# A change to a kernel

A Trainium2 kernel in raw Bass. Each change is traced through the code before it is run; then its result is given, and at the end why.

## The inputs

From the reference program:

~~~python
D_MODEL = 1024
BATCH = 1
SEQ = 512
DEPTH = 2
GRID_W = 64
CTX_LEN = 256
HEAD_DIM = 64
MIX_W = D_MODEL
Q_BLOCK = 128
ROPE_THETA = 10000.0
DIFF_HEADS = MIX_W // 2 // (2 * HEAD_DIM)
DIFF_QK = DIFF_HEADS * 2 * HEAD_DIM
DIFF_V = DIFF_HEADS * 2 * HEAD_DIM
GQA_HEADS = MIX_W // 2 // HEAD_DIM
GQA_KV_HEADS = max(1, GQA_HEADS // 4)
GQA_GROUP = GQA_HEADS // GQA_KV_HEADS
GQA_Q = GQA_HEADS * HEAD_DIM
GQA_KV_W = GQA_KV_HEADS * HEAD_DIM
AB_Q = DIFF_QK + GQA_Q
AB_KV = DIFF_QK + DIFF_V + 2 * GQA_KV_W
AB_OUT = DIFF_V + GQA_Q
WINDOW = 128
WIN_HEADS = MIX_W // 2 // HEAD_DIM
WIN_KV_HEADS = max(1, WIN_HEADS // 4)
WIN_GROUP = WIN_HEADS // WIN_KV_HEADS
WIN_Q = WIN_HEADS * HEAD_DIM
WIN_KV_W = WIN_KV_HEADS * HEAD_DIM
NA_HEADS = MIX_W // 2 // HEAD_DIM
NA_W = NA_HEADS * HEAD_DIM
NA_ROWS_MAX = 8
NA_COLS = 16
CD_Q = WIN_Q + NA_W
CD_KV = 2 * WIN_KV_W + 2 * NA_W
CD_OUT = WIN_Q + NA_W
N_GROUPS = 4
EXPERTS_PER_GROUP = 8
TOP_K_IN_GROUP = 2
MOE_BLOCK = 128
def setup_inputs(seed=0):
    out = dict(first_inputs(seed))
    for name, value in second_inputs(seed + 1).items():
        if name != "x":
            out[name + "_2"] = value
    return out
def setup_inputs(seed=0):
    import zlib
    import numpy as np
    out = dict(_drawn_inputs(seed))
    spreads = {}
    factors = {'mod_b': 3.254,
     'diff_lambda': 5.607,
     'diff_subln_g': 8.0,
     'gqa_qk_g': 24.886,
     'win_sink': 59.336,
     'na_rpb': 64.0,
     'moe_b_group': 28.322,
     'moe_b_router': 21.578,
     'b_alpha_2': 2.874,
     'gla_norm_g_2': 6.053,
     'b_gate_2': 8.0,
     'post_mix_g_2': 3.43,
     'pre_ffn_g_2': 3.343,
     'post_ffn_g_2': 50.572,
     'ff_conv_b_2': 4.932}
    for name, (base, spread) in spreads.items():
        noise = np.random.default_rng([zlib.crc32(name.encode()), seed]).standard_normal(out[name].shape)
        drawn = base * np.exp(spread * noise) if base else spread * noise
        out[name] = jnp.asarray(drawn.astype(out[name].dtype))
    for name, factor in factors.items():
        out[name] = (out[name] * factor).astype(out[name].dtype)
    return out
~~~

## The kernel

This version passes the check below. Parts that the changes do not touch are left out, as marked.

~~~python
from contextlib import ExitStack
import math
import numpy as np
import concourse.bass as bass
from concourse import mybir
F32 = mybir.dt.float32
I32 = mybir.dt.int32
ALU = mybir.AluOpType
ACT = mybir.ActivationFunctionType
AX = mybir.AxisListType
ds = bass.ds
P = 128
D = 1024
C = D // P
LAT, CTX = 512, 256
TOK = LAT + CTX
NLAT, NCTX = LAT // P, CTX // P
NTILE = NLAT + NCTX
DEPTH = 2
HD = 64
# ... lines 21 to 25 left out
NE = NG * EPG
# ... lines 27 to 33 left out
class Steps:
    def __init__(self, eng, sem):
        self.eng, self.sem, self.n = eng, sem, 0
    def __call__(self, ins):
        self.n += 1
        ins.then_inc(self.sem, 1)
        self.eng.wait_ge(self.sem, self.n)
    def settle(self):
        self.n += 1
        self.eng.sem_inc(self.sem, 1)
        self.eng.wait_ge(self.sem, self.n)
    def restart(self):
        self.eng.sem_clear(self.sem)
        self.n = 0
class Phase:
    POOL = 52
    FIRST = 150
    count = 0
    def __init__(self, nc):
        self.nc, self.stack = nc, ExitStack()
# ... lines 54 to 62 left out
    def sb(self, name, shape, dt=F32):
        return self.stack.enter_context(self.nc.sbuf_tensor(f"{name}_{Phase.count}", shape, dt))
    def ps(self, name, shape, dt=F32):
        return self.stack.enter_context(self.nc.psum_tensor(f"{name}_{Phase.count}", shape, dt))
    def sem(self, name):
        s = self.stack.enter_context(self.nc.semaphore(f"{name}_{Phase.count}", num=self.base + self.used))
        self.used += 1
        assert self.used <= Phase.POOL
        return s
# ... lines 72 to 75 left out
    def clear_other_pool(self, sp):
        if not self.first:
            sp.sem_clear(range(self.other, self.other + Phase.POOL))
# ... lines 79 to 85 left out
def projection_phase(nc, g, l, srcs, qT, kT, V, na_bias, share):
# ... lines 87 to 118 left out
    with Phase(nc) as ph:
# ... lines 120 to 140 left out
        lrow = None if first_l else ph.sb("lrow", [P, 2, D])
# ... lines 142 to 163 left out
        else:
            zeroed, table_in, padded, back_in, flipped, kept = (ph.sem(n) for n in ("zeroed", "table_in", "padded", "back_in", "flipped", "kept"))
            gate_in, lrow_in, lcol_in, lcol_turned = ph.sems("gate_in"), ph.sem("lrow_in"), ph.sem("lcol_in"), ph.sem("lcol_turned")
            weighted, var_ready, root_ready, norm_ready, n_ready, h_made, h_stored = (
                ph.sem(n) for n in ("weighted", "var_ready", "root_ready", "norm_ready", "n_ready", "h_made", "h_stored"))
# ... lines 169 to 177 left out
        def rows(t, j=0):
# ... lines 179 to 190 left out
        def _(sp):
            ph.clear_other_pool(sp)
            def load_row(t):
                if first_l:
                    src = srcs[0][tile(t), :] if t < NLAT else srcs[1][tile(t - NLAT), :]
                    sp.dma_start(rows(t), src).then_inc(row_in[t], 16)
                    return
                for j, src in enumerate((g["y"][tile(t), :], g["y"][tile(t + NTILE), :], g["h_mid"][tile(t), :])):
                    sp.dma_start(rows(t, j), src).then_inc(mid_in[t] if j == 2 else row_in[t], 16)
# ... lines 200 to 229 left out
            if not first_l:
# ... lines 231 to 233 left out
                for i, x in enumerate((g["ln_g"], g["ln_b"])):
                    sp.dma_start(lrow[:, i], x[0, 1:2, :].broadcast_to([P, D])).then_inc(lrow_in, 16)
# ... lines 236 to 248 left out
            if not first_l:
                sp.wait_ge(zeroed, 1)
                sp.dma_start(pad[:, PAD:PAD + NC], g["na_rpb"][0].rearrange("h r k -> (h r) k")).then_inc(table_in, 16)
                sp.wait_ge(table_in, 16)
                sp.dma_start(g["rpb_pad"], pad[:]).then_inc(padded, 16)
                sp.wait_ge(padded, 16)
            for n in range(N):
# ... lines 256 to 268 left out
                for t in rows_after(n - 1):
                    sp.wait_ge(h_made, t + 1)
                    sp.dma_start(g["h"][tile(t), :], rows(t)).then_inc(h_stored, 16)
# ... lines 272 to 284 left out
        def _(pe):
            def turn_rows(t):
# ... lines 287 to 291 left out
                else:
                    pe.wait_ge(n_ready, t + 2 if t else 1)
# ... lines 294 to 297 left out
                for k in range(C):
                    if not first_l and t == 0 and k == C // 2:
                        pe.wait_ge(n_ready, 2)
# ... lines 301 to 314 left out
            def turn_cols(dl):
                pe.wait_ge(added, 6 * dl + 2)
                for i in range(4):
                    strip = slice(32 * i, 32 * i + 2)
# ... lines 319 to 403 left out
        def _(act):
# ... lines 405 to 410 left out
            def weigh(t):
                if t < NTILE:
                    act.wait_ge(row_in[t], 32)
                    act.activation(rows(t), rows(t), ACT.Copy, scale=share[:, t, 0:1]).then_inc(weighted, 1)
            def norm(t):
# ... lines 416 to 419 left out
                for part in halves:
                    act.activation(rows(t)[:, part], rows(t)[:, part], ACT.Identity, scale=mv[:, t % 2, 3:4], bias=mv[:, t % 2, 4:5]).then_inc(n_ready, 1)
# ... lines 422 to 515 left out
        def _(dve):
            step = Steps(dve, order)
            dve.memset(eps[:], RMS_EPS if first_l else LN_EPS).then_inc(eps_set, 1)
            def gather(t):
                if t < NTILE:
                    dve.wait_ge(weighted, t + 1)
                    step(dve.scalar_tensor_tensor(out=rows(t), in0=rows(t, 1), scalar=share[:, t, 1:2], in1=rows(t), op0=ALU.mult, op1=ALU.add))
# ... lines 523 to 536 left out
            def complete(t):
                if t == 0:
                    dve.wait_ge(lrow_in, 32)
                dve.wait_ge(n_ready, t + 2)
                dve.wait_ge(turned, 2 * t + 2)
                step(dve.tensor_tensor(rows(t), rows(t), lrow[:, 0], ALU.mult))
                dve.tensor_tensor(rows(t), rows(t), lrow[:, 1], ALU.add).then_inc(h_made, 1)
# ... lines 544 to 564 left out
            def add_bias(j):
                dve.wait_ge(pieced, j + 1)
                for s in range(4):
                    strip = slice(32 * s, 32 * s + 2)
# ... lines 569 to 645 left out
def attention_phase(nc, g, l, srcs, qT, kT, V, logits, na_bias, early, turned_rows, gates):
    diff = 4 if l == 0 else 0
    last_l = l == DEPTH - 1
    total = NLAT if last_l else NTILE
# ... lines 650 to 692 left out
    with Phase(nc) as ph:
# ... lines 694 to 697 left out
        late_rows = ph.sb("late_rows", [P, total - (FRONT if diff else 0), C, P])
# ... lines 699 to 706 left out
        lrow = ph.sb("lrow", [P, 2, D])
# ... lines 708 to 710 left out
        o_late = ph.sb("o_late", [P, total - 3, 512]) if diff else None
# ... lines 712 to 715 left out
        ss = ph.sb("ss", [P, total, 4]) if diff else None
# ... lines 717 to 727 left out
        ss_ready, ss_root, o_ready, d_turned, d_moved, mixed, x_used = (
            ph.sem(n) for n in ("ss_ready", "ss_root", "o_ready", "d_turned", "d_moved", "mixed", "x_used"))
# ... lines 730 to 736 stand in the diff
        def oT(n):
            if not diff:
# ... lines 739 to 757 left out
        def _(sp):
# ... lines 759 to 776 left out
            for v in range(nv):
                for j, m in enumerate((2, 3, 4)):
                    sp.dma_start(mrow[:, v, j], g["mods"][l, v:v + 1, m * D:(m + 1) * D].broadcast_to([P, D])).then_inc(const_in, 16)
            sp.dma_start(lrow[:, 0], g["ln_g"][l, 0:1, :].broadcast_to([P, D])).then_inc(const_in, 16)
            sp.dma_start(lrow[:, 1], g["ln_b"][l, 0:1, :].broadcast_to([P, D])).then_inc(const_in, 16)
            sp.wait_ge(weighed, round_no(U, 0))
            for dst, name in ((gates.count, "count"), (gates.token, "token"), (gates.ones, "ones"), (gates.earlier, "earlier")):
                sp.dma_start(dst, g[name]).then_inc(table_in, 16)
            load_gate(sp, g, l, 0, 0)
            load_down(sp, g, l, 0, 0)
            load_gate(sp, g, l, 1, EPG, (0,) if diff else (0, 1))
            if not diff:
                load_down(sp, g, l, 1, EPG)
# ... lines 790 to 796 stand in the diff
                    sp.wait_ge(d_turned, 3)
                    load_gate(sp, g, l, 1, EPG, (1,))
                if diff and n == FRONT - 1:
                    sp.wait_ge(mixed, 2 * FRONT)
                    load_down(sp, g, l, 1, EPG)
                if n + 2 < total:
# ... lines 803 to 805 left out
            sp.wait_ge(h_stored, 16 * total)
            sp.wait_ge(f_stored, 16 * total)
            sp.wait_ge(first_in, 32 if diff else 64)
        @block.gpsimd
        def _(pool):
            step = Steps(pool, order_p)
            def rows(v, i):
                if i == 0:
                    step(pool.tensor_scalar(mrow[:, v, 2], mrow[:, v, 2], 1.0, None, ALU.add))
                elif i == 1:
                    step(pool.tensor_tensor(r[:], lrow[:, 1], mrow[:, v, 2], ALU.mult))
                elif i == 2:
                    step(pool.tensor_tensor(mrow[:, v, 1], mrow[:, v, 1], r[:], ALU.add))
                else:
                    pool.tensor_tensor(mrow[:, v, 2], mrow[:, v, 2], lrow[:, 0], ALU.mult).then_inc(rows_made, 1)
            for u in range(U):
# ... lines 822 to 827 left out
                if 16 <= u < 16 + 8 * nv and u % 2 == 0:
                    rows((u - 16) // 8, (u - 16) // 2 % 4)
            pool.wait_ge(table_in, 64)
            count, token, tie, rank_at = gates.count, gates.token, gates.tie[0:NE], gates.rank_at[0:NE]
            step(pool.tensor_copy(key[:, 0:NE], count[0:NE, 0:NE]))
# ... lines 833 to 839 left out
            step(pool.tensor_scalar(group[:], group[:], 0.0, None, ALU.is_equal))
# ... lines 841 to 843 left out
            step(pool.tensor_copy(rank_at, count[0:NE, 0:NE]))
            q4 = (NE - SLOTS) // 4
            quarters = rank_at[:, SLOTS:SLOTS + 4 * q4].rearrange("p (j q) -> p q j", q=4)
            for q, (sign, first_rank) in enumerate(((1.0, 0), (1.0, 2 * q4), (-1.0, 2 * q4 - 1), (1.0, 3 * q4))):
                for w0, w1, j0 in ((0, LATER, q4 - LATER), (LATER, q4, 0)):
                    step(pool.tensor_scalar(quarters[:, q, w0:w1], count[0:NE, 0:w1 - w0], sign, float(SLOTS + first_rank + sign * j0),
                                            ALU.mult, ALU.add))
            step(pool.tensor_scalar(gates.strip, token[:, 0:1], float(UNIT), -float(STRIPS), ALU.is_ge, ALU.add))
            for s in range(2, STRIPS):
                step(pool.tensor_scalar(gates.m[:, 0, 8:9], token[:, 0:1], float(s * UNIT), None, ALU.is_ge))
                step(pool.tensor_tensor(gates.strip, gates.strip, gates.m[:, 0, 8:9], ALU.add))
            for k in range(2):
# ... lines 856 to 865 stand in the diff
                if u >= U:
                    return
                n, p = where(u)
                if u >= 2:
                    pe.wait_ge(shifted if last_l else e_ready, u - 1)
                def product(b, piece):
                    at, k0, w = piece
                    rows = slice(b * HD, (b + 1) * HD)
                    return pe.matmul(pS[u % 2][:, at:at + w], qT[rows, p, tile(n)], kT[rows, k_chunk(p), k0:k0 + w], start=True, stop=True)
# ... lines 875 to 892 left out
            def turn(u, k):
# ... lines 894 to 903 left out
                for j, (i, b) in enumerate(turns(u)[4 * k:4 * k + 4]):
# ... lines 905 to 945 left out
            def route(n):
                if n:
                    pe.wait_ge(logged, n)
# ... lines 949 to 996 left out
        def _(act):
# ... lines 998 to 1047 left out
            if diff:
                act.wait_ge(ss_ready, total)
# ... lines 1050 to 1069 left out
        def _(dve):
# ... lines 1071 to 1183 left out
            def choose(n):
                m, tmp, x, oh = gates.m[:, n], gates.tmp, gates.x, gates.oh
                def first_max(src, n_src, m_at, out, op1=None):
                    step(dve.tensor_reduce(m[:, m_at:m_at + 1], src, AX.X, ALU.max))
                    step(dve.scalar_tensor_tensor(out=tmp[:, 0:n_src], in0=src, scalar=m[:, m_at:m_at + 1], in1=gates.down[:, 0:n_src],
                                                  op0=ALU.is_equal, op1=ALU.mult))
                    step(dve.tensor_reduce(m[:, 8:9], tmp[:, 0:n_src], AX.X, ALU.max))
                    if op1 is None:
                        step(dve.tensor_scalar(out, tmp[:, 0:n_src], m[:, 8:9], None, ALU.is_equal))
                    else:
                        step(dve.tensor_scalar(out, tmp[:, 0:n_src], m[:, 8:9], -1.0, ALU.is_equal, op1))
                if n == 0:
                    dve.wait_ge(prepared, 1)
                dve.wait_ge(routed, n + 1)
                dve.tensor_tensor(logits[:, n, :], pO[:, 36 * n:36 * n + 36], rb[:], ALU.add).then_inc(logged, 1)
                dve.wait_ge(logged, n + 1)
                first_max(logits[:, n, 0:NG], NG, 0, gates.og, ALU.add)
                step(dve.scalar_tensor_tensor(out=x.rearrange("p (a b) -> p a b", a=NG),
                                              in0=gates.og.rearrange("p (a o) -> p a o", o=1).broadcast_to([P, NG, EPG]), scalar=-NEG,
                                              in1=logits[:, n, NG:36].rearrange("p (a b) -> p a b", a=NG), op0=ALU.mult, op1=ALU.add))
# ... lines 1204 to 1207 left out
                step(dve.tensor_tensor(gates.upto[:, n + 1], gates.upto[:, n], gates.both[:, n], ALU.add))
            for n in range(total):
                v = side(n)[0]
# ... lines 1211 to 1218 stand in the diff
                add_rows(n, 1)
                dve.bn_aggr(mv[:, 0:2], bn[:]).then_inc(var_ready, 1)
                scale_o(n + 2)
                dve.wait_ge(root_ready, n + 1)
                step(dve.reciprocal(mv[:, 3:4], mv[:, 2:3]))
                for half in range(2):
                    x = columns(half)
                    dve.tensor_scalar(r[:, x], r[:, x], mv[:, 0:1], mv[:, 3:4], ALU.subtract, ALU.mult).then_inc(n_ready, 1)
                    dve.wait_ge(n_ready, 2 * n + half + 1)
                    if n and half == 0:
                        dve.wait_ge(f_turned, 2 * n)
# ... lines 1230 to 1237 stand in the diff
    step(dve.bn_stats(bn[:, 1, :], r[:, 512:1024]))
    dve.bn_aggr(mv[:, 0:2], bn[:]).then_inc(var_ready, 1)
    dve.wait_ge(root_ready, n + 1)
    step(dve.reciprocal(mv[:, 3:4], mv[:, 2:3]))
    step(dve.tensor_scalar(f[:], r[:], mv[:, 0:1], mv[:, 3:4], ALU.subtract, ALU.mult))
    step(dve.tensor_tensor(f[:], f[:], lrow[:, 0], ALU.mult))
BIG = 1 << 20
UNIT = 32
STRIPS = P // UNIT
# ... lines 1247 to 1253 stand in the diff
    return NE + 2 * nt * P // UNIT
def loads_before(l, i):
# ... lines 1256 to 1259 left out
class Gates:
    def __init__(self, flat, nt):
        self.flat, self.at = flat, 0
        self.xg = self.take(2, D // STRIPS)
        self.xT = self.take(C, UNIT)
        self.kept = self.at
        self.count, self.ones, self.earlier = (self.take(P) for _ in range(3))
        self.token, self.row1, self.strip = self.take(NTILE), self.take(2 * nt), self.take(1)
        self.down, self.x, self.tmp, self.og = self.take(NE), self.take(NE), self.take(NE), self.take(NG)
        self.oh, self.both, self.upto = self.take(2, nt, NE), self.take(nt, NE), self.take(nt + 1, NE)
        self.m = self.take(nt, 12)
        self.tie, self.rank_at = self.take(NE + 1), self.take(NE)
    def units_only(self):
        self.at = self.kept
# ... lines 1274 to 1283 left out
def load_gate(sp, g, l, i, e, parts=(0, 1)):
    b = i % SLOTS
    for j in parts:
        name = ("moe_w1", "moe_w3")[j]
        sp.dma_start(slot_of(g, "w13", b)[:, j], g[name][l, ds(e, 1)].rearrange("a (p k) n -> p (a k) n", p=P)).then_inc(g["w13_in"][b], 16)
# ... lines 1289 to 1300 stand in the diff
        integer = ph.sb("integer", [P, 2 * nt], I32)
        item = ph.sb("item", [P, 2 * nt])
        place = ph.sb("place", [P, 2 * nt])
        slot = ph.sb("slot", [P, 2 * nt, UNIT])
        at = ph.sb("at", [P, 2 * nt, NU])
        four = ph.sb("four", [UNIT, STRIPS, UNIT])
# ... lines 1307 to 1312 left out
        table = ph.sb("table", [UNIT, 2, NU])
        empty = ph.sb("empty", [UNIT, NU])
        second_half = ph.sb("second_half", [UNIT, NU])
        pC = ph.ps("pC", [P, 512])
        pR = ph.ps("pR", [P, 512])
        pL = ph.ps("pL", [P, 512])
        pV = ph.ps("pV", [P, 512])
        pG = ph.ps("pG", [P, 512])
# ... lines 1321 to 1334 stand in the diff
            for i in (2, 3):
                load_gate(sp, g, l, i, i * EPG)
                if i == 2:
# ... lines 1338 to 1341 left out
            act.activation(m[:, :, 4:8], m[:, :, 4:8], ACT.Exp).then_inc(exp_out, 1)
            act.wait_ge(exp_in, 2)
            act.activation(m[:, :, 9:10], m[:, :, 9:10], ACT.Exp).then_inc(exp_out, 1)
        @block.gpsimd
# ... lines 1346 to 1354 stand in the diff
                for _ in range(n):
                    pe.matmul(pW[:, 0:P], ident[:], ident[:], start=True, stop=True)
            pe.matmul(pC[0:NE, 0:NE], gates.ones[:, 0:NE], gates.upto[:, nt], start=True, stop=True)
            pe.matmul(pC[0:NE, NE:NE + 1], gates.upto[:, nt], gates.ones[:, 0:1], start=True, stop=True).then_inc(counted, 1)
            pe.matmul(pR[:, 0:nt * NE], gates.ones, gates.upto[:, 0:nt].rearrange("p a n -> p (a n)"), start=True, stop=False)
            pe.matmul(pR[:, 0:nt * NE], gates.earlier, gates.both.rearrange("p a n -> p (a n)"), start=False, stop=False)
            keep_busy(BUSY["listed"])
            pe.wait_ge(listed, 1)
            pe.matmul(pL[:, 0:2 * NE], gates.ones[0:NE, :], listing[:, 0:2].rearrange("p a n -> p (a n)"), start=True, stop=True).then_inc(placed, 1)
            keep_busy(BUSY["begun"])
            pe.wait_ge(begun, 1)
            pe.matmul(pR[:, 0:nt * NE].rearrange("p (a n) -> p a n", n=NE), gates.ones[0:NE, :],
                      listing[:, 2:3].broadcast_to([NE, nt, NE]), start=False, stop=True).then_inc(spread, 1)
# ... lines 1368 to 1377 stand in the diff
            pe.wait_ge(four_made, 1)
            pe.wait_ge(tabled, 1)
            pe.matmul(pG[:, 0:2 * NU], four[:].rearrange("p a n -> p (a n)"), table[:].rearrange("p a n -> p (a n)"), start=True, stop=True).then_inc(copied, 1)
        @block.vector
        def _(dve):
            step = Steps(dve, order)
            dve.tensor_tensor(m[:, :, 4:8], logits[:, 0:nt, 0:NG], m[:, :, 0:1].broadcast_to([P, nt, NG]), ALU.subtract).then_inc(exp_in, 1)
            dve.tensor_tensor(m[:, :, 9:10], m[:, :, 2:3], m[:, :, 1:2], ALU.subtract).then_inc(exp_in, 1)
            dve.memset(gather_at[:, NU:NU + 3], BIG)
# ... lines 1387 to 1393 left out
            dve.tensor_scalar(listing[:, 0], gates.rank_at[0:NE], by_count[:], need[:], ALU.is_equal, ALU.mult)
            dve.tensor_scalar(listing[:, 1], gates.rank_at[0:NE], by_count[:], token[0:NE, 0:1], ALU.is_equal, ALU.mult).then_inc(listed, 1)
            dve.tensor_scalar(above[:], gates.rank_at[0:NE], by_count[:], None, ALU.is_equal)
# ... lines 1397 to 1401 left out
            dve.tensor_scalar(listing[:, 2], ident[0:NE, 0:NE], begin[:], float(UNIT), ALU.mult, ALU.mult).then_inc(begun, 1)
            dve.tensor_copy(unit_end[:, 0:NE], end[:])
            dve.tensor_copy(unit_end[:, NE + 1:2 * NE + 1], sequence[:, 1])
            step(dve.tensor_scalar(odd[:], end[:, NE - 1:NE], 1.0, None, ALU.add))
            step(dve.tensor_copy(unit_end[:, NE:NE + 1], odd[:]))
            step(dve.tensor_scalar(unit_end[:, NE:NE + 1], unit_end[:, NE:NE + 1], 1, None, ALU.arith_shift_right))
            dve.wait_ge(spread, 1)
            step(dve.tensor_tensor(tmp2[:], oh.rearrange("p k t n -> p k (t n)"),
                                   pR[:, 0:nt * NE].rearrange("p (o n) -> p o n", o=1).broadcast_to([P, 2, nt * NE]), ALU.mult))
            step(dve.tensor_reduce(spot[:].rearrange("p (a o) -> p a o", o=1), tmp2[:].rearrange("p k (t n) -> p (k t) n", n=NE), AX.X, ALU.add))
            step(dve.tensor_copy(integer[:], spot[:]))
            step(dve.tensor_scalar(integer[:], integer[:], 5, None, ALU.arith_shift_right))
            step(dve.tensor_copy(item[:], integer[:]))
            dve.scalar_tensor_tensor(out=place[:], in0=item[:], scalar=-float(UNIT), in1=spot[:], op0=ALU.mult, op1=ALU.add).then_inc(placed_in, 1)
# ... lines 1416 to 1423 stand in the diff
            dve.wait_ge(exp_out, 2)
            step(dve.tensor_reduce(m[:, :, 10:11], m[:, :, 4:8], AX.X, ALU.add))
            step(dve.tensor_scalar(m[:, :, 11:12], m[:, :, 9:10], 1.0, None, ALU.add))
            dve.wait_ge(filled, 1)
            step(dve.tensor_scalar(empty[:], pV[0:UNIT, 0:NU], 0.0, EMPTY, ALU.is_equal, ALU.mult))
            dve.tensor_scalar(second_half[:], pV[0:UNIT, 0:NU], float(T + 1), -float(STRIPS * T), ALU.is_ge, ALU.mult)
            step(dve.scalar_tensor_tensor(out=table[:, 1], in0=pV[0:UNIT, 0:NU], scalar=float(STRIPS), in1=empty[:], op0=ALU.mult, op1=ALU.add))
            dve.tensor_tensor(table[:, 0], table[:, 1], second_half[:], ALU.add).then_inc(tabled, 1)
            step(dve.tensor_tensor(m[:, :, 10:11], m[:, :, 10:11], m[:, :, 11:12], ALU.mult))
# ... lines 1433 to 1441 stand in the diff
    XW = YW = D // STRIPS
    w13_in, w2_in = g["w13_in"], g["w2_in"]
    with Phase(nc) as ph:
        at_x = ph.sb("at_x", [P, 2], I32)
        at_y = ph.sb("at_y", [P, 2], I32)
        xg, xT = gates.xg, gates.xT
        gates.units_only()
        hs, hh, hT, y = gates.take(P), gates.take(P), gates.take(HC, UNIT), gates.take(2, YW)
        pH = ph.ps("pH", [P, 512])
        pY = ph.ps("pY", [P, 512])
# ... lines 1452 to 1459 stand in the diff
            return eng.value_load(unit_end[0:1, i:i + 1], min_val=1, max_val=NU)
        def pairs_of(eng):
            return eng.value_load(unit_end[0:1, NE:NE + 1], min_val=NE // 2, max_val=NU // 2)
        def strip(s):
            return slice(s * UNIT, (s + 1) * UNIT)
        @block.sync
        def _(sp):
            ph.clear_other_pool(sp)
            load_down(sp, g, l, 3, 3 * EPG)
            for i in range(SLOTS, NE):
                e = sp.value_load(unit_end[0:1, NE + 1 + i:NE + 2 + i], min_val=0, max_val=NE - 1)
# ... lines 1471 to 1476 left out
        def _(pool):
            last_row, last_out = pool.to_reg(STRIPS * T - 1), pool.to_reg(2 * STRIPS * T - 1)
            step = Steps(pool, order)
            x_rows = g["f"][0:T, :].rearrange("t (s n) -> (t s) n", s=STRIPS)
            y_rows = g["y"][0:2 * T, :].rearrange("t (s n) -> (t s) n", s=STRIPS)
            def gather(u, b):
                step(pool.tensor_copy(at_x[:, b:b + 1], gather_at[:, ds(u, 1)]))
                pool.indirect_dma_start(out=xg[:, b], out_offset=None, in_=x_rows,
                                        in_offset=bass.IndirectOffsetOnAxis(ap=at_x[:, b:b + 1], axis=0),
                                        bounds_check=last_row, oob_is_err=False).then_inc(x_in[b], 16)
# ... lines 1487 to 1494 stand in the diff
                scatter(b)
            pool.wait_ge(x_turned, 1)
            gather(2, 0)
            n = pool.value_load(unit_end[0:1, 2 * NE + 1:2 * NE + 2], min_val=NE // 2 - 1, max_val=NU // 2 - 1)
            def pair(p):
                for b in range(2):
                    pool.wait_ge(x_turned, 2 * p + b + 2)
                    gather(2 * p + b + 3, 1 - b)
                    pool.wait_ge(y_out[b], 16 * (p + 1))
                    pool.wait_ge(y_moved, 2 * p + b + 1)
                    step(pool.tensor_copy(at_y[:, b:b + 1], scatter_at[:, ds(2 * p + b, 1)]))
# ... lines 1506 to 1512 left out
            for b in range(2):
                pool.wait_ge(y_out[b], 16 * (n + 2))
                pool.wait_ge(x_in[b], 16 * (n + 3 - b))
        @block.tensor
        def _(pe):
            for _ in range(BUSY["units"]):
                pe.matmul(pW[:, 0:P], g["ident"][:], g["ident"][:], start=True, stop=True)
            start = 0
            for i in range(NE):
# ... lines 1522 to 1524 left out
                with pe.Fori(start, end) as u:
                    pe.wait_ge(x_turned, u + 1)
                    for k in range(C):
                        for s in range(STRIPS):
                            last = pe.matmul(pH[strip(s), 0:2 * P].rearrange("p (j n) -> p j n", j=2), xT[:, k, :],
# ... lines 1530 to 1532 left out
                    for k in range(HC):
                        if k % half == 0:
                            pe.wait_ge(h_turned, 2 * u + k // half + 1)
                        for s in range(STRIPS):
                            last = pe.matmul(pY[strip(s), 0:YW], hT[:, k, :], slot_of(g, "w2", b)[:, k, s * YW:(s + 1) * YW],
# ... lines 1538 to 1541 left out
        def _(act):
            n = pairs_of(act)
            with act.Fori(0, n) as p:
                for b in range(2):
# ... lines 1546 to 1548 left out
                    act.wait_ge(y_out[b], 16 * (p + 1))
# ... lines 1550 to 1552 left out
        def _(dve):
            def turn_x(p, b):
                dve.wait_ge(x_in[b], 16 * (p + 1))
                dve.transpose(xT[:], xg[:, b].rearrange("p (c k) -> p k c", k=C)).then_inc(x_turned, 1)
# ... lines 1557 to 1574 left out
def combine_turn_phase(nc, g, l, share, gain, hT, rc):
    with Phase(nc) as ph:
        y = ph.sb("y", [P, NLAT, 3, D])
        sq = ph.sb("sq", [P, D])
        gate, lrow = ph.sb("gate", [P, D]), ph.sb("lrow", [P, 2, D])
# ... lines 1580 to 1590 left out
        weighted, var_ready, root_ready, norm_ready, n_ready, h_made, h_stored, rooted, inverse, scaled, turned, moved = (
            ph.sem(n) for n in ("weighted", "var_ready", "root_ready", "norm_ready", "n_ready", "h_made", "h_stored", "rooted", "inverse", "scaled", "turned", "moved"))
# ... lines 1593 to 1596 left out
        def _(sp):
            ph.clear_other_pool(sp)
            for t in range(NLAT):
# ... lines 1600 to 1603 left out
                if t == 1:
                    for i, x in enumerate((g["ln_g"], g["ln_b"])):
                        sp.dma_start(lrow[:, i], x[l, 1:2, :].broadcast_to([P, D])).then_inc(lrow_in, 16)
# ... lines 1607 to 1617 left out
            sp.dma_start(rc["count"][:], g["count"][:, 0:32]).then_inc(small_in, 16)
# ... lines 1619 to 1633 left out
        def _(act):
# ... lines 1635 to 1637 left out
            def weigh(t):
                if t < NLAT:
                    act.wait_ge(row_in[t], 32)
                    act.activation(y[:, t, 0], y[:, t, 0], ACT.Copy, scale=share[:, t, 0:1]).then_inc(weighted, 1)
# ... lines 1642 to 1645 left out
            def norm(t):
                act.wait_ge(norm_ready, t + 1)
                act.activation(y[:, t, 0], y[:, t, 0], ACT.Identity, scale=mv[:, t % 2, 3:4], bias=mv[:, t % 2, 4:5]).then_inc(n_ready, 1)
# ... lines 1649 to 1680 left out
        def _(dve):
# ... lines 1682 to 1684 left out
            def gather(t):
                if t < NLAT:
                    dve.wait_ge(weighted, t + 1)
                    step(dve.scalar_tensor_tensor(out=y[:, t, 0], in0=y[:, t, 1], scalar=share[:, t, 1:2], in1=y[:, t, 0], op0=ALU.mult, op1=ALU.add))
# ... lines 1689 to 1700 left out
            def complete(t):
                dve.wait_ge(n_ready, t + 1)
# ... lines 1703 to 1705 left out
                dve.tensor_tensor(y[:, t, 0], y[:, t, 0], lrow[:, 1], ALU.add).then_inc(h_made, 1)
# ... lines 1707 to 1753 left out
        step(dve.scalar_tensor_tensor(out=ang[:], in0=cos[:], scalar=-c, in1=ang[:], op0=ALU.mult, op1=ALU.add))
# ... lines 1755 to 1780 left out
def recurrent_phase(nc, g, hT, yT, cos, sin, rc, T):
    BLK = 32
    SHORT = 6 * 2 * BLK
    with Phase(nc) as ph:
        wa, wu, ba, ones, gn, cw, count, token, pos, inv, gv = (
# ... lines 1786 to 1798 left out
        S = ph.sb("S", [P, NLAT - 1, GH, P])
# ... lines 1800 to 1830 left out
        def _(pool):
# ... lines 1832 to 1835 left out
            for t in range(NLAT):
# ... lines 1837 to 1839 left out
                for b in range(4):
                    rows = slice(b * BLK, (b + 1) * BLK)
                    pool.tensor_copy(ST[rows, t % 2, :, rows].rearrange("p (c b) i -> p b c i", b=2), red[rows].rearrange("p (b c i) -> p b c i", b=2, c=2)).then_inc(diag_moved, 1)
# ... lines 1843 to 1850 left out
        def _(pe):
# ... lines 1852 to 1859 left out
            def rows(n):
# ... lines 1861 to 2159 left out
        S = ph.sb("S", [P, 2, 3, C // 2, HN])
# ... lines 2161 to 2266 left out
def merge_phase(nc, g, hT, yT, QK, dv, merged, mask, bias, spare, T0):
    H, S3 = 4, 3
    DSC = 128.0 ** -0.5
    NU = H * NLAT
    HT = LAT // 2
    def segments(t):
        out, at = [], 0
# ... lines 2274 to 2285 left out
    with Phase(nc) as ph:
# ... lines 2287 to 2299 left out
        copied, posted, z_ready, s_made, t_made, order_p = (
            ph.sem(n) for n in ("copied", "posted", "z_ready", "s_made", "t_made", "order_p"))
        block = ph.block()
        ring, ring_in, ident = g["ring"], g["ring_in"], g["ident"]
        S = [x[:].rearrange("p (k n) -> p k n", n=P) for x in (*spare, ph.sb("s4", [P, LAT]))]
# ... lines 2305 to 2418 left out
        def _(act):
            def copy_first(n):
# ... lines 2421 to 2424 left out
                act.activation(p1[:], bank(q)[:, 0:HT], ACT.Copy).then_inc(copied, 1)
# ... lines 2426 to 2465 left out
        def _(dve):
# ... lines 2467 to 2507 left out
            def add_first(n):
                q, c = use(n), n % 16
                dve.wait_ge(copied, GATES.index(n) // 2 + 1)
# ... lines 2511 to 2546 left out
def feed_forward_phase(nc, g, merged, hT):
# ... lines 2548 to 2552 left out
    with Phase(nc) as ph:
# ... lines 2554 to 2560 left out
        xg = ph.sb("xg", [P, 2, LAT])
        S = ph.sb("S", [P, 2, 3, C // 2, 2 * P])
# ... lines 2563 to 2566 left out
        T = merged[:].rearrange("p k n -> p (k n)").rearrange("p (i k n) -> p i k n", i=4, k=C // 2)
        Z = r[:].rearrange("p a n -> p (a n)").rearrange("p (z n) -> p z n", z=8)
        const_in, x_in, conv_in, eps_set, order, order_a = (ph.sem(n) for n in ("const_in", "x_in", "conv_in", "eps_set", "order", "order_a"))
# ... lines 2570 to 2611 left out
        def _(sp):
# ... lines 2613 to 2619 left out
            for t in range(NLAT):
                sp.dma_start(x[:, t], g["h"][tile(t), :]).then_inc(x_in, 16)
# ... lines 2622 to 2733 left out
        def _(act):
# ... lines 2735 to 2756 left out
            for f in range(NF):
# ... lines 2758 to 2763 left out
                act.activation(xg[:, b], Z[:, 3:5].rearrange("p z n -> p (z n)"), ACT.Identity, scale=cw[:, 2, f:f + 1], bias=cw[:, 3, f:f + 1]).then_inc(started[b], 1)
                act.wait_ge(summed[b], f // 2 + 1)
                act.activation(xg[:, b], xg[:, b], ACT.Gelu_apprx_tanh).then_inc(gelu[b], 1)
# ... lines 2767 to 2775 left out
        def _(dve):
# ... lines 2777 to 2796 left out
            for t in range(NLAT):
                if t == 0:
                    dve.wait_ge(x_in, 16 * NLAT)
# ... lines 2800 to 2856 left out
            for f in range(NF):
# ... lines 2858 to 2879 left out
                dve.tensor_tensor(aT[:, f], xg[:, b], Z[:, 1:3].rearrange("p z n -> p (z n)"), ALU.mult).then_inc(done[b], 1)
# ... lines 2881 to 2896 left out
def program(nc, g):
    Phase.count = 0
# ... lines 2899 to 2906 left out
    with ExitStack() as whole:
        ident = whole.enter_context(nc.sbuf_tensor("ident", [P, P], F32))
        ident_in = whole.enter_context(nc.semaphore("ident_in"))
        g["ring_in"] = [whole.enter_context(nc.semaphore(f"ring_in{b}")) for b in range(RING)]
        g["w13_in"], g["w2_in"] = ([whole.enter_context(nc.semaphore(f"{n}{b}")) for b in range(SLOTS)] for n in ("w13_in", "w2_in"))
        g["ident_dram"], g["ident"], g["ident_in"] = g["ident"], ident, ident_in
        g["mcol"] = whole.enter_context(nc.sbuf_tensor("mcol", [P, DEPTH, 2, C, 2], F32))
        srcs = (g["x"][0], g["ctx"][0])
        shares, share = [whole.enter_context(nc.sbuf_tensor(f"share{l}", [P, NTILE, 2], F32)) for l in range(DEPTH)], None
        for l in range(DEPTH):
            nt = NTILE if l < DEPTH - 1 else NLAT
            with ExitStack() as layer:
                def keep(name, shape, dt=F32, stack=layer):
                    return stack.enter_context(nc.sbuf_tensor(f"{name}{l}", shape, dt))
# ... lines 2921 to 2927 left out
                logits = keep("logits", [P, NTILE, 36])
                before, share = share, shares[l]
# ... lines 2930 to 2940 left out
                gates = Gates(spare, nt)
                attention_phase(nc, g, l, srcs, qT, kT, V, logits, bias, early, turned_rows, gates)
                with ExitStack() as experts:
                    gather_at = keep("gather_at", [P, units(NTILE) + 3], I32, experts)
                    scatter_at = keep("scatter_at", [P, units(NTILE)], I32, experts)
                    unit_end = keep("unit_end", [P, 2 * NE + 2], I32, experts)
# ... lines 2947 to 2955 stand in the diff
                return stack.enter_context(nc.sbuf_tensor(name, shape, F32))
            hT, merged = keep2("hT", [P, C, LAT]), keep2("merged", [P, C, LAT])
            T = merged[:].rearrange("p k n -> p (k n)").rearrange("p (i k n) -> p i k n", i=4, k=C // 2)
            g["ring"] = keep2("ring", [P, RING, C, 512])
            with ExitStack() as branches:
                yT = keep2("yT", [P, 12, LAT], branches)
                cos, sin = keep2("cos2", [P, LAT], branches), keep2("sin2", [P, LAT], branches)
                with ExitStack() as decays:
                    rc = {n: decays.enter_context(nc.sbuf_tensor(f"rc_{n}", s, d)) for n, s, d in (
                        ("wa", [P, C, 32], F32), ("wu", [P, 2, P], F32), ("ba", [P, 2], F32), ("ones", [P, P], F32), ("gn", [P, 1], F32),
                        ("count", [P, 32], F32), ("token", [P, NTILE], F32), ("pos", [P, LAT], I32), ("inv", [P, 1], F32),
                        ("cw", [P, 3, 4], F32), ("gv", [P, NLAT, 512], F32))}
                    combine_turn_phase(nc, g, DEPTH - 1, share, g["pre_mix_g_2"], hT, rc)
# ... lines 2969 to 2975 left out
def constants():
# ... lines 2977 to 3004 left out
    k["count"] = np.tile(np.arange(P, dtype=f), (P, 1))
# ... lines 3006 to 3021 left out
~~~

## The check

Each version is built for the chip and then run in the instruction-level simulator with its race detector on. The run must end, and the outputs must be finite and agree with the reference within bounds. A version can fail by a data race, a semaphore race, a deadlock, NaN or inf, wrong values, a read of memory that it has not written, or a refusal by the build. The simulator fills memory that was never written with NaN and refuses most reads of bytes that still belong to an earlier tile.

## Change 1, to the kernel above

~~~diff
--- before.py
+++ after.py
@@ -730,7 +730,7 @@
         h_in, var_ready, root_ready, n_ready, h_ready, f_ready, h_stored, f_stored = (
             ph.sem(n) for n in ("h_in", "var_ready", "root_ready", "n_ready", "h_ready", "f_ready", "h_stored", "f_stored"))
         f_turned, f_moved, routed, order, order_p = (ph.sem(n) for n in ("f_turned", "f_moved", "routed", "order", "order_p"))
-        table_in, prepared, logged, h_half = (ph.sem(n) for n in ("table_in", "prepared", "logged", "h_half"))
+        table_in, prepared, logged = (ph.sem(n) for n in ("table_in", "prepared", "logged"))
         block = ph.block()
         ident = g["ident"]
         n_const = 1 + 2 + 2 + 3 * nv + 2
@@ -790,7 +790,6 @@
             for n in range(total):
                 sp.wait_ge(f_ready, 2 * n + 2)
                 sp.dma_start(g["f"][tile(n), :], f[:]).then_inc(f_stored, 16)
-                sp.wait_ge(h_half, n + 1)
                 sp.wait_ge(h_ready, n + 1)
                 sp.dma_start(g["h_mid"][tile(n), :], h[:, n % 2]).then_inc(h_stored, 16)
                 if diff and n == 1:
@@ -856,10 +855,6 @@
                 step(pool.tensor_scalar(gates.row1[:, k * total:(k + 1) * total], token[:, 0:total], float(k * total * P + 1), None, ALU.add))
             step(pool.memset(gates.upto[:, 0], 0.0))
             pool.tensor_scalar(gates.down, count[:, 0:NE], -1.0, float(P), ALU.mult, ALU.add).then_inc(prepared, 1)
-            for n in range(total):
-                pool.wait_ge(n_ready, 2 * n + 1)
-                step(pool.tensor_tensor(h[:, n % 2, 0:512], r[:, 0:512], lrow[:, 0, 0:512], ALU.mult))
-                pool.tensor_tensor(h[:, n % 2, 0:512], h[:, n % 2, 0:512], lrow[:, 1, 0:512], ALU.add).then_inc(h_half, 1)
         @block.tensor
         def _(pe):
             def score(u):
@@ -1211,8 +1206,6 @@
                 if n == 0:
                     dve.wait_ge(const_in, 16 * n_const)
                     dve.wait_ge(rows_made, nv)
-                else:
-                    dve.wait_ge(h_half, n)
                 add_rows(n, 0)
                 if n:
                     choose(n - 1)
@@ -1230,8 +1223,8 @@
                         dve.wait_ge(f_stored, 16 * n)
                     step(dve.tensor_tensor(f[:, x], r[:, x], mrow[:, v, 2, x], ALU.mult))
                     dve.tensor_tensor(f[:, x], f[:, x], mrow[:, v, 1, x], ALU.add).then_inc(f_ready, 1)
-                step(dve.tensor_tensor(h[:, n % 2, 512:D], r[:, 512:D], lrow[:, 0, 512:D], ALU.mult))
-                dve.tensor_tensor(h[:, n % 2, 512:D], h[:, n % 2, 512:D], lrow[:, 1, 512:D], ALU.add).then_inc(h_ready, 1)
+                step(dve.tensor_tensor(h[:, n % 2], r[:], lrow[:, 0], ALU.mult))
+                dve.tensor_tensor(h[:, n % 2], h[:, n % 2], lrow[:, 1], ALU.add).then_inc(h_ready, 1)
             choose(total - 1)
 def layer_norm_rows(dve, step, r, f, bn, mv, lrow, var_ready, root_ready, n):
     dve.bn_stats(bn[:, 0, :], r[:, 0:512])
@@ -1247,7 +1240,7 @@
 SLOTS = 4
 LATER = 2
 FRONT = 4
-BUSY = {"rows": 15, "gates": 12, "listed": 3, "begun": 4, "slots": 6, "table": 2, "units": 18}
+BUSY = {"rows": 21, "gates": 18, "listed": 3, "begun": 4, "slots": 9, "table": 3, "units": 26}
 W13, W2 = 2 * C * DE, DE // P * D
 MAGIC = 1.5 * 2 ** 23
 def units(nt):
@@ -1289,12 +1282,15 @@
 def load_down(sp, g, l, i, e):
     b = i % SLOTS
     sp.dma_start(slot_of(g, "w2", b)[:], g["moe_w2"][l, ds(e, 1)].rearrange("a (p k) n -> p (a k) n", p=P)).then_inc(g["w2_in"][b], 16)
-def routing_phase(nc, g, l, nt, logits, share, gather_at, scatter_at, unit_end, gates):
+def first_gather(pool, g, nt, xg, gather_at, u, landed):
+    x_rows = g["f"][0:nt * P, :].rearrange("t (s n) -> (t s) n", s=STRIPS)
+    pool.indirect_dma_start(out=xg[:, u], out_offset=None, in_=x_rows,
+                            in_offset=bass.IndirectOffsetOnAxis(ap=gather_at[:, u:u + 1], axis=0),
+                            bounds_check=pool.to_reg(STRIPS * nt * P - 1), oob_is_err=False).then_inc(landed, 16)
+def routing_phase(nc, g, l, nt, logits, share, gather_at, scatter_at, unit_end, gates, x_in):
     T = nt * P
     NU = units(nt)
     EMPTY = float(1 << 14)
-    by_pool = 5 * nt // 6
-    by_vector = 2 * nt - by_pool
     with Phase(nc) as ph:
         tmp2 = ph.sb("tmp2", [P, 2, nt * NE])
         spot = ph.sb("spot", [P, 2 * nt])
@@ -1321,14 +1317,12 @@
         pW = ph.ps("pW", [P, 512])
         exp_in, exp_out, counted, listed, placed, begun, spread = (
             ph.sem(n) for n in ("exp_in", "exp_out", "counted", "listed", "placed", "begun", "spread"))
-        placed_in, slotted, itemed, itemed_p, filled, tabled, four_made, copied = (
-            ph.sem(n) for n in ("placed_in", "slotted", "itemed", "itemed_p", "filled", "tabled", "four_made", "copied"))
+        placed_in, slotted, itemed, filled, tabled, four_made, copied, gather_ready = (
+            ph.sem(n) for n in ("placed_in", "slotted", "itemed", "filled", "tabled", "four_made", "copied", "gather_ready"))
         order = ph.sem("order")
         block = ph.block()
         m, oh, token = gates.m, gates.oh, gates.token
         ident = g["ident"]
-        def fill_item(eng, i):
-            return eng.tensor_scalar(at[:, i], gates.count[:, 0:NU], item[:, i:i + 1], gates.row1[:, i:i + 1], ALU.is_equal, ALU.mult)
         @block.sync
         def _(sp):
             ph.clear_other_pool(sp)
@@ -1346,9 +1340,9 @@
         def _(pool):
             pool.tensor_copy(four[:], ident[0:UNIT, 0:UNIT].rearrange("p (o n) -> p o n", o=1).broadcast_to([UNIT, STRIPS, UNIT])).then_inc(four_made, 1)
             pool.memset(gates.xg[:], 0.0)
-            pool.wait_ge(placed_in, 1)
-            for i in range(by_vector, 2 * nt):
-                fill_item(pool, i).then_inc(itemed_p, 1)
+            pool.wait_ge(gather_ready, 1)
+            for b in range(2):
+                first_gather(pool, g, nt, gates.xg, gather_at, b, x_in[b])
         @block.tensor
         def _(pe):
             def keep_busy(n):
@@ -1368,10 +1362,7 @@
             keep_busy(BUSY["slots"])
             pe.wait_ge(slotted, 1)
             for i in range(2 * nt):
-                if i < by_vector:
-                    pe.wait_ge(itemed, i + 1)
-                else:
-                    pe.wait_ge(itemed_p, i - by_vector + 1)
+                pe.wait_ge(itemed, i + 1)
                 last = pe.matmul(pV[0:UNIT, 0:NU], slot[:, i], at[:, i], start=(i == 0), stop=(i == 2 * nt - 1))
             last.then_inc(filled, 1)
             keep_busy(BUSY["table"])
@@ -1416,8 +1407,8 @@
             dve.wait_ge(placed_in, 1)
             dve.tensor_tensor(slot[:], gates.count[:, 0:UNIT].rearrange("p (o n) -> p o n", o=1).broadcast_to([P, 2 * nt, UNIT]),
                               place[:].rearrange("p (a o) -> p a o", o=1).broadcast_to([P, 2 * nt, UNIT]), ALU.is_equal).then_inc(slotted, 1)
-            for i in range(by_vector):
-                fill_item(dve, i).then_inc(itemed, 1)
+            for i in range(2 * nt):
+                dve.tensor_scalar(at[:, i], gates.count[:, 0:NU], item[:, i:i + 1], gates.row1[:, i:i + 1], ALU.is_equal, ALU.mult).then_inc(itemed, 1)
             dve.tensor_scalar(unit_end[:, NE - 1:NE], unit_end[:, NE:NE + 1], 1, None, ALU.arith_shift_left)
             step(dve.tensor_scalar(odd[:], unit_end[:, NE:NE + 1], -1.0, None, ALU.add))
             dve.tensor_copy(unit_end[:, 2 * NE + 1:2 * NE + 2], odd[:])
@@ -1433,9 +1424,9 @@
             step(dve.reciprocal(share[:, 0:nt, 0:1], m[:, :, 10:11]))
             dve.tensor_tensor(share[:, 0:nt, 1:2], share[:, 0:nt, 0:1], m[:, :, 9:10], ALU.mult)
             dve.wait_ge(copied, 1)
-            dve.tensor_scalar(gather_at[:, 0:NU], pG[:, 0:NU], gates.strip, None, ALU.add)
+            dve.tensor_scalar(gather_at[:, 0:NU], pG[:, 0:NU], gates.strip, None, ALU.add).then_inc(gather_ready, 1)
             step(dve.tensor_scalar(scatter_at[:, 0:NU], pG[:, NU:2 * NU], gates.strip, None, ALU.add))
-def expert_phase(nc, g, l, nt, gather_at, scatter_at, unit_end, gates):
+def expert_phase(nc, g, l, nt, gather_at, scatter_at, unit_end, gates, x_in, y_out):
     T = nt * P
     HC = DE // P
     NU = units(nt)
@@ -1452,8 +1443,6 @@
         pW = ph.ps("pW", [P, 512])
         x_turned, hidden, silu, gated, h_turned, multiplied, y_moved, order = (
             ph.sem(n) for n in ("x_turned", "hidden", "silu", "gated", "h_turned", "multiplied", "y_moved", "order"))
-        x_in, y_out = ([ph.stack.enter_context(nc.semaphore(f"unit_{n}{b}_{l}", num=Phase.FIRST - 8 + 4 * l + 2 * i + b)) for b in range(2)]
-                       for i, n in enumerate(("x_in", "y_out")))
         block = ph.block()
         half = HC // 2
         def end_of(eng, i):
@@ -1487,8 +1476,6 @@
             def scatter(b):
                 pool.indirect_dma_start(out=y_rows, out_offset=bass.IndirectOffsetOnAxis(ap=at_y[:, b:b + 1], axis=0),
                                         in_=y[:, b], in_offset=None, bounds_check=last_out, oob_is_err=False).then_inc(y_out[b], 16)
-            for b in range(2):
-                gather(b, b)
             step(pool.memset(at_y[:], BIG))
             step(pool.memset(y[:], 0.0))
             for b in range(2):
@@ -2947,9 +2934,11 @@
                     for b in (2, 3):
                         g["w13"].append(keep(f"w13_{b}", [P, 2, C, DE], stack=experts))
                     g["w2"].append(keep("w2_2", [P, DE // P, D], stack=experts))
-                    routing_phase(nc, g, l, nt, logits, share, gather_at, scatter_at, unit_end, gates)
+                    x_in, y_out = ([experts.enter_context(nc.semaphore(f"unit_{n}{b}_{l}", num=Phase.FIRST - 8 + 4 * l + 2 * i + b)) for b in range(2)]
+                                   for i, n in enumerate(("x_in", "y_out")))
+                    routing_phase(nc, g, l, nt, logits, share, gather_at, scatter_at, unit_end, gates, x_in)
                     g["w2"].append(keep("w2_3", [P, DE // P, D], stack=experts))
-                    expert_phase(nc, g, l, nt, gather_at, scatter_at, unit_end, gates)
+                    expert_phase(nc, g, l, nt, gather_at, scatter_at, unit_end, gates, x_in, y_out)
                 srcs = (g["h"][0:LAT, :], g["h"][LAT:TOK, :])
         with ExitStack() as mix:
             def keep2(name, shape, stack=mix):
~~~

### Trace

1. Hunks, in order.
- H1: semaphore `h_half` is dropped from `attention_phase`.
- H2: SP loses `sp.wait_ge(h_half, n + 1)` before the `h_mid` store.
- H3: GpSimd loses its loop over `h[:, n % 2, 0:512]`, with `pool.wait_ge(n_ready, 2 * n + 1)` and the `h_half` increments.
- H4: DVE loses `dve.wait_ge(h_half, n)`.
- H5: DVE writes all of `h[:, n % 2]` from `r[:]` and `lrow`.
- H6: five of the `BUSY` counts of dummy matmuls grow.
- H7: new `first_gather`, an indirect DMA from `g["f"]` into `xg[:, u]`, indexed by `gather_at[:, u:u + 1]`; `by_pool` and `by_vector` go.
- H8: `itemed_p` out, `gather_ready` in; `fill_item` goes.
- H9: routing GpSimd waits on `gather_ready`, then issues two gathers that increment `x_in[0]` and `x_in[1]`.
- H10: PE waits on `itemed` for all `2 * nt` items.
- H11: DVE fills all of `at`.
- H12: the `gather_at[:, 0:NU]` write increments `gather_ready`; `expert_phase` takes `x_in`, `y_out`.
- H13: those semaphores are no longer created in `expert_phase`.
- H14: the expert phase loses `gather(b, b)` for b = 0, 1.
- H15: `x_in` and `y_out` are created on the `experts` stack, with the same numbers.

2. H1 to H5, `h` and `r`.
Does the store still wait for both halves? SP keeps `sp.wait_ge(h_ready, n + 1)`. `h_ready` now rides on the add that covers all 1024 columns, so trip 0 waits for 1 and trip 5 for 6.
Are both halves of `r` complete when H5 reads them? In the half loop, `dve.wait_ge(n_ready, 2 * n + half + 1)` waits for 1 and 2 at n = 0, and for 11 and 12 at n = 5.
`dve.wait_ge(h_half, n)` kept trip n from overwriting `r` while GpSimd read it. That reader is gone. The new read of `r[:]` is inside `step(...)`, so it completes before `add_rows(n + 1, 0)`.
The add reads `h` after the same `step`. The lines that fill `h[:, n % 2]` again two trips later are left out; the store's own wait is unchanged.
`lrow` is covered by `dve.wait_ge(const_in, 16 * n_const)` at n = 0. All operands span 128 partitions in SBUF. These hunks leave nothing unordered in the printed lines.

3. H6. The extra matmuls of the routing and expert phases write only `pW[:, 0:P]` with `start=True`. `pW` is its own `[P, 512]` fp32 tensor, one full bank, so the open `pR` group keeps its bits. Only timing moves.

4. H8, H10, H11. With nt = 6, DVE increments `itemed` 12 times and PE waits for 1 to 12. With nt = 4 the counts are 1 to 8. DVE is the single producer, and `dve.wait_ge(placed_in, 1)` precedes the reads of `item`. `gates.row1` was written in the attention phase. The semaphore list still has eight names, so the pool count is unchanged. The counts agree.

5. H12 and the index read in H7.
DVE runs `dve.wait_ge(copied, 1)`, then writes `gather_at[:, 0:NU]` with `.then_inc(gather_ready, 1)`. GpSimd waits for 1 and reads columns 0 and 1 only.
`dve.memset(gather_at[:, NU:NU + 3], BIG)` touches other columns. The index operand is `[P, 1]` I32 in SBUF, the same shape and dtype as `at_x[:, b:b + 1]`. The bound is `STRIPS * nt * P - 1` = 3071 for nt = 6 and 2047 for nt = 4, equal to `last_row`. The index read is ordered by the wait.

6. H9, the neighbours on GpSimd. The stream is now:
`pool.memset(gates.xg[:], 0.0)`
`pool.wait_ge(gather_ready, 1)`
gather into `xg[:, 0]`, gather into `xg[:, 1]`.
The memset writes 2 × 256 fp32 per partition. Each gather writes one 256-element half of the same bytes.
What orders the memset's completion before the DMA writes? The memset has no `then_inc` and no `step`; this GpSimd block has no `Steps` object.
Does `gather_ready` carry it indirectly? Its chain is DVE ← `copied` ← PE ← `four_made` and `tabled`. `four_made` is attached to the `tensor_copy` in front of the memset, so it says nothing about the memset. `tabled` comes from DVE. `itemed_p`, the only GpSimd increment that followed the memset, is removed.
Does program order on GpSimd close it? The Trainium skill, GPSIMD Engine Reference, states that consecutive Pool instructions are not a barrier between the Q7 cores, and that completion gates what waits on the instruction's semaphore and does not hold back the next Pool instruction. The gather's bytes are written by the DMA engines, not by the core that zeroes those partitions.
The expert phase uses `step(pool.memset(y[:], 0.0))` before its scatters, which is the ordering missing here. Before the change the memset and the first gathers lay in different phases.
In time the memset finishes long before `gather_ready` rises, so the values would likely be right. Still, two writes to `xg` have no semaphore path between them, on every schedule, first in layer 0.

7. H9, DMAs across the phase end. The routing GpSimd block ends without a wait of its own on `x_in`.
`xg` is taken below `self.kept`, and `units_only()` reuses only the bytes above it, so `hs`, `hh`, `hT` and `y` do not overlap it.
`gather_at` lives on the `experts` stack. `turn_x` waits `dve.wait_ge(x_in[b], 16 * (p + 1))` before reading `xg[:, b]`.
`g["f"]` was stored under `sp.wait_ge(f_stored, 16 * total)`. The lines that close a phase are left out.

8. H13, H15. The numbers are 150 − 8 + 4l + 2i + b, which gives 142 to 145 for l = 0 and 146 to 149 for l = 1. `clear_other_pool` clears 52 semaphores from `self.other`; its definition is left out, and `FIRST = 150` lies above these numbers. The Trainium skill, DMA: Bandwidth & Descriptors, asks that a DMA semaphore be 0 at first use, and each layer has its own four. No printed line clears them between the phases.

9. H14, counts.
`x_in[0]`: 16 from routing, 32 after `gather(2, 0)`, then +16 per pair at b = 1. `x_in[1]`: 16 from routing, then +16 per pair at b = 0.
The totals equal those before, since two gathers were moved, not dropped. The closing waits `16 * (n + 3 - b)` are untouched.
`at_x` is written by `step(pool.tensor_copy(...))` before every read, and `gather(2, 0)` follows `pool.wait_ge(x_turned, 1)`. No deadlock or unwritten read arises here.

10. Weighing. The attention hunks, the item counts and the semaphore totals close. The one open fault is step 6: the unsignalled `pool.memset(gates.xg[:], 0.0)` against the gather into `xg[:, 0]`. It is structural and is met in the first routing phase, ahead of anything at the phase boundary in step 7. The forecast is that the race detector reports a data race on `xg`.

Verdict before the run: it fails with a data race (chance of passing: 27 in 100).

### Result

The version failed with a data race.

~~~text
RaceCondition: Single-core race (core 0)
WRITE(room0) without proper synchronization with prior op WRITE(room0) which is Pool instruction #70, but this WRITE is only synchronized with Pool instructions through #69. The current op is SDMA packets on SWDGE queue 0 (qPoolDynamic) engines 0,1,2,3,4,5,6,7,8,9,10,11,12,13,14,15 (#0 on engine 0).
Prior Instruction I-4871 :  PL Memset out=[dt.float32@room0_set+12288:[[14592, 128], [1, 512]]] mode=Const constant=0 
Current Instruction I-4875 :  PL DMACopy out=[dt.float32@room0_set+12288:[[14592, 128], [1, 256]]] in=[dt.float32@f_set:[[256, 3072], [1, 256]], dt.int32@gather_at0_set:[[83, 128], [1, 1]], R[Pool_val_3071_4873]] queue=qPoolDynamic mode=Copy oob_is_err=False cce_op=AluOpType.bypass single_packet=False ant_dge_precooked=False  update:S[unit_x_in0_0]+=16
~~~

## Trying a fix

Step 6 found this fault. Pool instruction #70 is `pool.memset(gates.xg[:], 0.0)`, 512 columns; the current write is the layer-0 gather into `xg[:, 0]`, 256 columns, bound 3071, raising `unit_x_in0_0`. Synchronization reaches only #69, likely the copy carrying `four_made`.

~~~diff
--- before.py
+++ after.py
@@ -1318,6 +1318,6 @@
         exp_in, exp_out, counted, listed, placed, begun, spread = (
             ph.sem(n) for n in ("exp_in", "exp_out", "counted", "listed", "placed", "begun", "spread"))
-        placed_in, slotted, itemed, filled, tabled, four_made, copied, gather_ready = (
-            ph.sem(n) for n in ("placed_in", "slotted", "itemed", "filled", "tabled", "four_made", "copied", "gather_ready"))
+        placed_in, slotted, itemed, filled, tabled, four_made, copied, gather_ready, zeroed = (
+            ph.sem(n) for n in ("placed_in", "slotted", "itemed", "filled", "tabled", "four_made", "copied", "gather_ready", "zeroed"))
         order = ph.sem("order")
         block = ph.block()
@@ -1340,5 +1340,6 @@
         def _(pool):
             pool.tensor_copy(four[:], ident[0:UNIT, 0:UNIT].rearrange("p (o n) -> p o n", o=1).broadcast_to([UNIT, STRIPS, UNIT])).then_inc(four_made, 1)
-            pool.memset(gates.xg[:], 0.0)
+            pool.memset(gates.xg[:], 0.0).then_inc(zeroed, 1)
+            pool.wait_ge(zeroed, 1)
             pool.wait_ge(gather_ready, 1)
             for b in range(2):
~~~

The memset's own increment of `zeroed` and the wait for 1 order all 512 columns before both gathers. The producer precedes its wait on GpSimd, so no deadlock arises. The printed routing semaphores rise from 16 to 17, far below 52. The remaining risk is the phase boundary: its closing lines are left out. The later waits on `x_in[b]` order the readers, so a pass is likely. Chance of passing: 86 in 100.

The patched version passed the check.

The run confirms that the memset's missing increment was the reported race, and that nothing in the check was hidden behind it; the patched version was not run on a chip. It cures the fault. The wait gives up no printed overlap, since GpSimd has no other work before the gathers, and both gathers stay in `routing_phase`. The forecast's remark on the phase end rested on left-out lines.

## Why change 1 failed

The deciding rule comes from the message and from the Trainium skill, GPSIMD Engine Reference: an instruction's completion gates what waits on its semaphore and does not hold back the next Pool instruction. A wait on `gather_ready` therefore covers the `tensor_copy` that feeds its chain, and not the memset behind it. In the earlier kernel each first gather followed `step(pool.tensor_copy(at_x[:, b:b + 1], gather_at[:, ds(u, 1)]))`, which waits on a GpSimd instruction later than the memset; the phase boundary, whose lines are left out, lay between them as well.

On a chip late zeros would erase gathered rows; the long chain through `copied` likely lets the memset finish first (not run), so harm is not settled.

The trace in hindsight. Step 6 decided it: it followed `gather_ready` back to `four_made` and found no increment on the memset.

Step 8's "`FIRST = 150` lies above these numbers" holds, with 142 to 149 recounted, and step 4's "so the pool count is unchanged" holds at eight names.

Steps 2, 7 and 8 rested on left-out lines: the refill of `h[:, n % 2]`, the phase end and `self.other`. The patched version leaves those places unchanged, so the check accepts them. Step 6's remark that values would likely be right was not tested by a run.

To carry over. When a DMA issued from GpSimd writes bytes that an earlier GpSimd instruction wrote, check that a wait or an explicit drain before the DMA covers that write, a wait directly or through another engine: an increment waited on covers it if it comes from the write itself or, as the check counts, from a later GpSimd compute instruction. A wait whose chain starts at an earlier GpSimd instruction covers only the instructions up to that one.
